# A change to a kernel

A Trainium2 kernel in Tile for eight cores. Each change is traced through the code before it is run; then its result is given, and at the end why.

## The inputs

From the reference program:

~~~python
D_MODEL = 1024
BATCH = 1
SEQ = 512
DEPTH = 2
GRID_W = 64
NA_HEADS = 8
NA_HEAD_DIM = 64
NA_WIDTH = NA_HEADS * NA_HEAD_DIM
NA_WIN_R = 8
NA_WIN_C = 16
DA_HEADS = 4
DA_HEAD_DIM = 64
DA_V_DIM = 2 * DA_HEAD_DIM
DA_WIDTH = DA_HEADS * DA_V_DIM
MIX_WIDTH = NA_WIDTH + DA_WIDTH
IN_COLS = 4 * NA_WIDTH + 4 * DA_WIDTH
Q_BLOCK = 128
T5_BUCKETS = 32
T5_MAX_EXACT = 8
T5_MAX_DIST = 128
NORM_EPS = 1e-6
SUBLN_EPS = 1e-5
kernel_name = "hybrid_natten_diffattn_encoder"
_drawn_inputs = setup_float32
def setup_float32(seed: int = 0) -> dict:
    key = jax.random.key(0)
    ks = jax.random.split(key, 12)
    f32 = jnp.float32
    x = jax.random.normal(ks[0], (BATCH, SEQ, D_MODEL), f32)
    norm_g = 1.0 + 0.01 * jax.random.normal(ks[1], (DEPTH, D_MODEL), f32)
    w_in = jax.random.normal(ks[2], (DEPTH, D_MODEL, IN_COLS), f32) * D_MODEL ** -0.5
    na_rpb = 0.1 * jax.random.normal(ks[3], (DEPTH, NA_HEADS, 2 * NA_WIN_R - 1, 2 * NA_WIN_C - 1), f32)
    lambda_q1 = 0.1 * jax.random.normal(ks[4], (DEPTH, DA_HEAD_DIM), f32)
    lambda_k1 = 0.1 * jax.random.normal(ks[5], (DEPTH, DA_HEAD_DIM), f32)
    lambda_q2 = 0.1 * jax.random.normal(ks[6], (DEPTH, DA_HEAD_DIM), f32)
    lambda_k2 = 0.1 * jax.random.normal(ks[7], (DEPTH, DA_HEAD_DIM), f32)
    subln_g = 1.0 + 0.01 * jax.random.normal(ks[8], (DEPTH, DA_V_DIM), f32)
    t5_table = 0.1 * jax.random.normal(ks[9], (T5_BUCKETS, DA_HEADS), f32)
    w_out = jax.random.normal(ks[10], (DEPTH, MIX_WIDTH, D_MODEL), f32) * MIX_WIDTH ** -0.5
    final_g = 1.0 + 0.01 * jax.random.normal(ks[11], (D_MODEL,), f32)
    return {"x": x, "norm_g": norm_g, "w_in": w_in, "na_rpb": na_rpb,
            "lambda_q1": lambda_q1, "lambda_k1": lambda_k1,
            "lambda_q2": lambda_q2, "lambda_k2": lambda_k2,
            "subln_g": subln_g, "t5_table": t5_table,
            "w_out": w_out, "final_g": final_g}
def setup_float32(seed=0):
    import zlib
    import numpy as np
    out = dict(_drawn_inputs(seed))
    spreads = {}
    factors = {'norm_g': 5.848, 'na_rpb': 7.171, 'lambda_q1': 2.965, 'subln_g': 8.0, 'final_g': 5.654}
    for name, (base, spread) in spreads.items():
        noise = np.random.default_rng([zlib.crc32(name.encode()), seed]).standard_normal(out[name].shape)
        drawn = base * np.exp(spread * noise) if base else spread * noise
        out[name] = __import__('jax').numpy.asarray(drawn.astype(out[name].dtype))
    for name, factor in factors.items():
        out[name] = (out[name] * factor).astype(out[name].dtype)
    return out
def setup_inputs():
    return {k: jnp.asarray(v).astype(jnp.bfloat16) for k, v in setup_float32(0).items()}
~~~

## The kernel

This version passes the check below. Parts that the changes do not touch are left out, as marked.

~~~python
import math
import numpy as np
import ml_dtypes
import concourse.bass as bass
from concourse import mybir
BF = mybir.dt.bfloat16
F16 = mybir.dt.float16
F32 = mybir.dt.float32
F32R = mybir.dt.float32r
ALU = mybir.AluOpType
ACT = mybir.ActivationFunctionType
GROUPS = [list(range(8))]
# ... lines 13 to 32 left out
def _consts():
# ... lines 34 to 43 left out
    perm = np.zeros((128, 128), np.float32)
    for c in range(16):
        for r in range(8):
# ... lines 47 to 54 stand in the diff
        self.alloc, self.uses, self.bias = alloc, uses, bias
# ... lines 56 to 63 stand in the diff
            t.uses.append(alloc)
        for p in t.uses:
            p.users.append(t)
        for d in t.deps:
            d.succ.append(t)
        self.tasks.append(t)
        return t
    def run(self):
        order = list(self.tasks)
# ... lines 73 to 95 stand in the diff
                        st = max(st, d.end + (self.SAME if d.eng == e else self.HOP) + self.LAT.get(d.eng, 0.0))
                    cand = (st, dur, t, e)
                    if best is None or self._better(cand, best):
                        best = cand
# ... lines 100 to 119 stand in the diff
            emitted.append((st, len(emitted), t, e))
        for st, _, t, e in sorted(emitted, key=lambda x: x[:2]):
            if t is None:
                self.filler(e)
# ... lines 124 to 153 left out
def _body(tc, ins, outs):
    nc = tc.nc
    out = outs[0]
    w_in, w_out = ins["w_in"], ins["w_out"]
    oh_d = nc.inline_tensor(_bucket_onehot(), name="c_onehot")
# ... lines 159 to 171 stand in the diff
        ssg = [SB([128, 8, 2], F32, name=f"ssg{a}") for a in range(2)]
        zg = [SB([128, 8, 130], F32, name=f"zg{a}") for a in range(2)]
        shared = [t[:] for t in (*xg, *yg[0], *yg[1], *ssg, *zg)]
        xt = SB([128, 4, 1024], BF, name="xt")
# ... lines 176 to 182 stand in the diff
            "kb": (5, 128, 128), "qb": (4, 256, 128), "vb": (6, 384, 128), "gb": (7, 640, 128),
        }
        wz = SB([128, 512], BF, name="wz")
        nc.vector.memset(wz[:], 0.0)
# ... lines 187 to 210 left out
        pid = nc.partition_id()
        hd = pid // 2
        tp = pid % 2
        def load_w(l, which):
            g, dst, n = wplan[which]
            base = 512 * g
            off = pid * 64 + base if g < 4 else hd * 128 + base
            return nc.sync.dma_start(out=wraw[l][:, :, dst : dst + n], in_=wviews[l][:, :, bass.ds(off, n)])
        def load_wo(l, part):
            if part == 0:
# ... lines 221 to 227 stand in the diff
        nc.gpsimd.dma_start(out=vec[16:18, :], in_=ins["subln_g"][:, :])
        for i, nme in enumerate(("lambda_q1", "lambda_k1", "lambda_q2", "lambda_k2")):
            nc.gpsimd.dma_start(out=vec[18 + i : 19 + i, :], in_=ins[nme].rearrange("(o l) d -> o (l d)", o=1))
# ... lines 231 to 233 left out
        def gather(dst, src):
            sem = next(sem_i)
            inc = cc.remote_dma_broadcast_einops(dst, src, remote_sem=sem, repeat="R p f -> S p R f")
            trig = cc.last_trigger
            cc.wait_inc(sem, inc, acquire=[dst])
            return trig
        idb, flip = cn[:, 0:128], cn[:, 128:256]
        mhalf = SB([128, 4], F32, name="mhalf")
# ... lines 242 to 254 left out
        rrow = [SB([128, 4], F32, name=f"rrow{l}") for l in range(2)]
        rbc = [SB([128, 2, 2, 128], F32, name=f"rbc{l}") for l in range(2)]
        xss = SB([128, 4], F32, name="xss")
        xT = SB([128, 8, 2, 2, 128], F32R, name="xT")
        xTh = SB([128, 8, 2, 2, 128], F16, name="xTh")
# ... lines 260 to 265 stand in the diff
        t5h = SB([32, 1], BF, name="t5h")
        tb = SB([1, 992], BF, name="tb")
        tb_d = dp.tile([1, 992], BF, name="tb_d")
        vt = [SB([128, 4], F32, name=f"vt{i}") for i in range(5)]
# ... lines 270 to 272 left out
        gown = SB([128, 1], F32, name="gown")
# ... lines 274 to 276 left out
        wob = [SB([128, 4, 128], F16, name=f"wob{l}") for l in range(2)]
# ... lines 278 to 307 left out
        x1s = [SB([128, 2, 128], F16, name=f"x1s{a}") for a in range(2)]
        x1h = [SB([128, 2, 128], F16, name=f"x1h{a}") for a in range(2)]
        sqt = [SB([128, 2, 128], BF, name=f"sqt{a}") for a in range(2)]
        sss = [SB([128, 2], F32, name=f"sss{a}") for a in range(2)]
        tot = [SB([128, 2], F32, name=f"tot{a}") for a in range(2)]
        zs = [SB([128, 130], F32, name=f"zs{a}") for a in range(2)]
        zj = SB([128, 128], F32, name="zj")
# ... lines 315 to 329 stand in the diff
            elif e == "V":
                nc.vector.tensor_copy(o, i)
            else:
                nc.gpsimd.tensor_copy(o, i)
        dep_cls = mybir.DependencyInfo(mybir.DependencyClass.Sync, mybir.DependencyReason.DATA)
        warr = {(0, "kb"): 7.7, (0, "qb"): 9.2}
        def dma_chain():
            prev = [None]
            def sp(name, fn, dur, deps=(), ready=0.0, gate=None):
                box = {}
                def emit(e):
                    d = fn()
                    if gate is not None:
                        tc.add_manual_dep(d.ins, gate["trig"].ins.name, dep_cls, reason="load behind the exchange")
                t = add("sp_" + name, {"SP": 0.08}, emit, [*deps, prev[0]], ready)
                prev[0] = t
                return add("d_" + name, {"D": dur}, None, [t], 0.0)
            return sp
# ... lines 348 to 354 stand in the diff
        t_vps = add("vps", {"PE": 0.1}, f, ready=3.4, alloc=p_v, bias=2.0)
        t_gv = add("gv", {"V": 0.08}, lambda e: nc.vector.tensor_copy(gv[:], p_v.tile[:]), [t_vps], uses=[p_v])
# ... lines 357 to 363 stand in the diff
                nc.tensor.matmul(ps[:, 0:n], t5h[:], oh[:, bass.ds(32 - tp * 32 + 512 * i, n)], start=True, stop=True)
            t = add(f"tbp{i}", {"PE": 0.4}, f, [t_t5], ready=4.4, alloc=p)
            tbt.append(
                add(f"tb{i}", {"A": 0.48}, lambda e, i=i, p=p, n=n: nc.scalar.copy(tb[:, 512 * i : 512 * i + n], p.tile[:, 0:n]), [t], uses=[p], bias=4.0)
            )
        def issue_w(l, names):
            ts = None
# ... lines 371 to 396 stand in the diff
                    nc.tensor.transpose(ps[:, k, :], xt[:, b, 128 * k : 128 * k + 128], idb)
            rd = 3.8 + 0.8 * j
            tt = add(f"xt{b}", {"PE": 0.6}, f, ready=rd, alloc=p)
            def f(e, a=a, t=t, p=p):
                nc.vector.tensor_tensor(
                    xT[:, :, a, t, :], p.tile[:], gv[:, 0:8].unsqueeze(2).to_broadcast([128, 8, 128]), ALU.mult
                )
            t_xT[b] = add(f"xT{b}", {"V": 1.135}, f, [tt, t_gv], uses=[p])
            t_xTh[b] = add(
                f"xTh{b}", {"P": 0.98, "A": 1.04}, lambda e, a=a, t=t: copy(e, xTh[:, :, a, t, :], xT[:, :, a, t, :].bitcast(F32)), [t_xT[b]],
# ... lines 407 to 423 stand in the diff
                    nc.tensor.matmul(
                        ps[:, j], rrow[l][:, b : b + 1].to_broadcast([128, 128]), ident[:], is_transpose=True, start=True, stop=True
                    )
            t1 = add(f"rps{l}{blocks[0]}", {"PE": 0.07 * n}, f, [dep, t_id], alloc=p)
# ... lines 428 to 433 left out
        def own_r(l, a, dep):
            return add(
                f"rown{l}{a}", {"V": 0.07}, lambda e: nc.vector.tensor_copy(layers[l].r_own[:, a : a + 1], rrow[l][:, bass.ds(tp * 2 + a, 1)]), [dep]
            )
        def conv(name, lo, dep, ready):
            return add(
                "conv" + name, {"P": 0.98, "A": 1.04, "V": 0.7}, lambda e: copy(e, wt0[:, :, lo : lo + 128], wraw[0][:, :, lo : lo + 128]), dep, ready
            )
        c_kb = conv("kb", 128, [], 7.7)
# ... lines 443 to 449 stand in the diff
            t1 = add(f"nbp{l}", {"PE": 0.15}, f, deps, ready, alloc=p)
            res = []
            for i in range(3):
                def f2(e, i=i):
                    nc.vector.scalar_tensor_tensor(
                        nab[l][:, i], p.tile[:, 0:248].rearrange("p (r c) -> p c r", c=31), -1.0,
                        cn[:, 256 + 31 * i : 287 + 31 * i].unsqueeze(2).to_broadcast([128, 31, 8]), ALU.mult, ALU.max,
                    )
                res.append(add(f"nb{l}{i}", {"V": 0.33}, f2, [t1], uses=[p]))
            return res
# ... lines 460 to 472 stand in the diff
        t1 = add("lamT", {"PE": 0.1}, f, ready=7.5, alloc=p_l)
        def f(e):
            nc.vector.tensor_copy(lam[:], p_l.tile[:, 16:22])
            for l in range(2):
                nc.vector.tensor_scalar(sgn[:, l : l + 1], lam[:, l : l + 1], 1.0 - laminit[l], None, ALU.mult)
            nc.vector.tensor_copy(gown[:], gv[:, bass.ds(pid + 8, 1)])
            nc.vector.memset(lprod[:], 0.0)
            for l in range(2):
# ... lines 481 to 487 stand in the diff
        t1 = add("lamD", {"PE": 0.5}, f, [t_lam], alloc=p_d)
        t2 = add("lexp", {"A": 0.06}, lambda e: nc.scalar.activation(lexp[:], p_d.tile[:], ACT.Exp), [t1], uses=[p_d])
        def f(e):
            for l in range(2):
                nc.vector.tensor_tensor(neglam[:, l : l + 1], lexp[:, 2 * l + 1 : 2 * l + 2], lexp[:, 2 * l : 2 * l + 1], ALU.subtract)
            for l in range(2):
                nc.vector.tensor_scalar(neglam[:, l : l + 1], neglam[:, l : l + 1], -laminit[l], None, ALU.add)
        t_nl = add("neglam", {"V": 0.4}, f, [t2])
        def scale_wo(l, deps):
            return add(
                f"wob{l}", {"P": 1.55, "V": 0.3}, lambda e: (nc.vector if e == "V" else nc.gpsimd).tensor_scalar(wob[l][:], woraw[l][:], sgn[:, l : l + 1], None, ALU.mult), deps
            )
        def asl(tile_, sl):
# ... lines 501 to 507 stand in the diff
            return xTh[:, k, a, t, :] if l == 0 else xg[a][:, k, t, :]
        def own_cols(l, a, k):
            src = xTh[:, k, a] if l == 0 else xg[a][:, k]
            return src.rearrange("p t n -> p (t n)")[:, bass.ds(tp * 128, 128)]
        def mm_T(l, ps, cols, sl):
            for k in range(8):
                nc.tensor.matmul(ps, wt[l][:, k, cols], rhs_T(l, sl, k), start=(k == 0), stop=(k == 7))
        def mm_rows(l, blocks, cols, ps):
            for j, b in enumerate(blocks):
                for k in range(8):
                    nc.tensor.matmul(ps[:, j], lhs_block(l, b, k), wraw[l][:, k, cols], start=(k == 0), stop=(k == 7))
        def mm_q(l, aa, ps):
            if l == 0:
                for k in range(8):
                    rhs = xT[:, k].rearrange("p a t n -> p a (t n)")[:, :, bass.ds(tp * 128, 128)]
                    nc.tensor.matmul(ps, wt0[:, k, 256:384], rhs, start=(k == 0), stop=(k == 7))
            else:
                for k in range(8):
                    nc.tensor.matmul(ps[:, 0], wraw[1][:, k, 256:384], own_cols(1, aa[0], k), start=(k == 0), stop=(k == 7))
        def mm_g(l, aa, ps):
            for j, a in enumerate(aa):
                for k in range(8):
                    nc.tensor.matmul(ps[:, j], own_cols(l, a, k), wraw[l][:, k, 640:768], start=(k == 0), stop=(k == 7))
        def ev_kb(l, sl, view, deps, p):
            n = 256 * (sl.stop - sl.start)
            def f(e):
                nc.vector.tensor_tensor(asl(layers[l].kT_b[:], sl), view(), rbc[l][:, sl], ALU.mult)
            return add(f"evkb{l}{sl.start}", {"V": 0.07 + 0.00104 * n}, f, deps, uses=[p])
        def ev_qa(l, sl, view, deps, p):
# ... lines 537 to 543 left out
            t2 = add(
                f"evka{l}{sl.start}", {"V": d}, lambda e: nc.vector.tensor_tensor(asl(s.kT_a[:], sl), view()[64:128], rbc[l][64:128, sl], ALU.mult), deps, uses=[p]
            )
            return [t1, t2]
        def ev_qb(l, sl, view, deps, p):
            n = 128 * (sl.stop - sl.start)
            def f(e):
                rb = rbc[l][:].rearrange("p a t n -> p a (t n)")[:, sl, bass.ds(tp * 128, 128)]
                nc.vector.scalar_tensor_tensor(layers[l].qT_b[:, sl], view(), -0.125, rb, ALU.mult, ALU.mult)
            return add(f"evqb{l}{sl.start}", {"V": 0.07 + 0.00104 * n}, f, deps, uses=[p])
        def ev_rows(name, l, dst, blocks, view, deps, p):
# ... lines 555 to 568 left out
        def gate_a(l, sl, deps):
# ... lines 570 to 572 left out
            t2 = add(f"thb{l}", {"V": 0.07 + 0.016 * n}, lambda e: nc.vector.tensor_scalar(s.tha[:, sl], s.tha[:, sl], 0.5, 0.5, ALU.mult, ALU.add), [t1])
            return add(f"ga{l}", {"V": 0.07 + 0.035 * n}, lambda e: nc.vector.tensor_tensor(s.ga[:, sl], s.tha[:, sl], s.vg_a[:, sl, 64:128], ALU.mult), [t2])
        def gate_b(l, aa, view, deps, p):
# ... lines 576 to 578 left out
            def f(e):
                for j, a in enumerate(aa):
                    if e == "A":
                        nc.scalar.activation(s.gr[:, a], view()[:, j], ACT.Copy, scale=s.r_own[:, a : a + 1])
                    else:
                        nc.vector.tensor_scalar(s.gr[:, a], view()[:, j], s.r_own[:, a : a + 1], None, ALU.mult)
            t1 = add(f"gr{l}{aa[0]}", {"A": 0.255 * n, "V": 0.2 * n}, f, deps, uses=[p])
            t2 = add(f"thg{l}{aa[0]}", {"A": 0.2 + 0.06 * n}, lambda e: nc.scalar.activation(s.thb[:, sl], s.gr[:, sl], ACT.Tanh, scale=0.5), [t1])
            return add(
                f"gb{l}{aa[0]}", {"V": 0.07 + 0.13 * n}, lambda e: nc.vector.scalar_tensor_tensor(s.gb[:, sl], s.thb[:, sl], 1.0, s.gr[:, sl], ALU.add, ALU.mult), [t2]
            )
        def side_keys(l, deps):
            v = layers[l].vg_a
            def f(e):
                copy(e, vx[64:128, 1:4, :], v[64:128, 0:3, 0:64])
                copy(e, vx[0:64, 0:3, :], v[0:64, 1:4, 0:64])
            return add(f"vx{l}", {"P": 0.57, "V": 0.3}, f, deps)
        def na_steps(l, i, R):
            s, a, t = layers[l], i % 2, i // 2
# ... lines 598 to 604 stand in the diff
                key0, n = 128 * i - 64 + lo, hi - lo
                keys = s.kT_a[:].rearrange("p b n -> p (b n)")[:, key0 : key0 + n]
                nc.tensor.matmul(ps[:, lo:hi], s.qT_a[:, a, t, :], keys, start=True, stop=True)
# ... lines 608 to 618 left out
            def D(e):
                pt = ptile(pD, [128, 2, 128], F16, "napt")
# ... lines 621 to 630 left out
            def G(e):
                nc.vector.scalar_tensor_tensor(
                    s.yp[a][:, 128 + 64 * t : 192 + 64 * t], pF.tile[:], st[:, 3:4], s.ga[:, i, :], ALU.mult, ALU.mult
                )
            return add(nm + "G", {"V": 0.2}, G, [tF, tR, *R["ga"]], uses=[pF])
# ... lines 636 to 645 stand in the diff
                    ps = ptile(pA, [128, 512], F32, "dalg")
                    nc.tensor.matmul(
                        ps[:], s.qT_b[64 * h : 64 * h + 64, a, :], s.kT_b[64 * h : 64 * h + 64].rearrange("p b n -> p (b n)"),
# ... lines 649 to 661 left out
                def D(e, p=p, pD=pD):
                    pt = ptile(pD, [128, 4, 128], F16, "dapt")
# ... lines 664 to 690 left out
            tP = add(nm + "P", {"P": 0.51}, lambda e: nc.gpsimd.tensor_tensor(st[:, 11:12], st[:, 10:11], mhalf[:, 0:1], ALU.pow), [tQ])
# ... lines 692 to 694 left out
        def exchange(name, dst, src, deps, dur):
            box = {}
            def f(e):
                box["trig"] = gather(dst, src)
# ... lines 699 to 715 stand in the diff
            def emit(e):
                d = fn()
                tc.add_manual_dep(d.ins, box["trig"].ins.name, dep_cls, reason="load behind the exchange")
            t = add("sp_" + name, {"SP": 0.08}, emit, [t1, *deps])
            return add("d_" + name, {"D": dur}, None, [t])
        both = slice(0, 2)
        order = (0, 2, 1, 3)
# ... lines 723 to 748 stand in the diff
        def attention(l, R):
            gd = [da_steps(l, a, R) for a in range(2)]
            gn = [na_steps(l, i, R) for i in range(4)]
            return [y_steps(l, a, gd[a], [gn[a], gn[2 + a]]) for a in range(2)]
        ag_y0 = attention(0, R0)
        ld[(1, "gb")] = gated_load("y01", "w1gb", lambda: load_w(1, "gb"), 1.456)
        nc_l1 = add(
# ... lines 756 to 761 left out
            ready=13.0,
        )
        t_fg = add("fg", {"P": 0.53}, lambda e: nc.gpsimd.dma_start(out=fg[:], in_=ins["final_g"][:].partition_broadcast(128)), [nc_l1])
        brw = add("d_braw1", {"D": 0.4}, None, [nc_l1])
        t_nb.append(na_bias(1, [brw], 0.0))
        s1 = layers[1]
# ... lines 768 to 774 stand in the diff
                for h in range(4):
                    nc.tensor.matmul(ps[:], wob[0][:, h], y[:, 2 * h : 2 * h + 2, 0:128], start=(h == 0), stop=False)
                for t in range(2):
# ... lines 778 to 789 stand in the diff
                    nc.tensor.matmul(ps[:, t : t + 1], sqt[a][:, t], ones_b[:], start=True, stop=True)
            t4 = add(f"sps{a}", {"PE": 0.12}, f, [t3], alloc=pS)
# ... lines 792 to 829 stand in the diff
        t_wob1 = scale_wo(1, [ld[("wo1", 0)], t_lam])
        ag_y1 = attention(1, R1)
# ... lines 832 to 847 stand in the diff
                            zs[a][:, 64 * t : 64 * t + 64].bitcast(F16), p.tile[:], fg[:], ALU.mult
                        ), [t1, t_fg], uses=[p],
                    )
                )
# ... lines 852 to 864 stand in the diff
                    if e == "V":
                        nc.vector.tensor_scalar(ob[a][t][:], src, fs[a][:, 2 + t : 3 + t], None, ALU.mult)
                    else:
                        nc.scalar.activation(ob[a][t][:], src, ACT.Copy, scale=fs[a][:, 2 + t : 3 + t])
                t6 = add(f"ob{a}{t}", {"V": 0.4, "A": 1.04}, f, [t5_, ag])
                def f(e, a=a, t=t):
                    b = 2 * t + a
                    nc.sync.dma_start(
                        out=out[0].rearrange("(r c) d -> c r d", c=64)[16 * b : 16 * b + 16], in_=ob[a][t][:].rearrange("p r n -> p (r n)")
                    )
# ... lines 875 to 878 left out
~~~

## The check

Each version is built for the chip and then run in the instruction-level simulator with its race detector on. The run must end, and the outputs must be finite and agree with the reference within bounds. A version can fail by a data race, a semaphore race, a deadlock, NaN or inf, wrong values, a read of memory that it has not written, or a refusal by the build. The simulator fills memory that was never written with NaN and refuses most reads of bytes that still belong to an earlier tile. Tile gives a tile its slot at its first write; tiles of one tag take their slots in the order in which the code first writes them, while other ready work may be reordered; a deadlock over slots is found when the kernel is built. The race detector takes semaphore waits and drains, with what follows from them, as order. Queue order serves between TensorE's matmuls and transposes, except in the row-tile case below; on another engine it does not order a compute instruction's write after an earlier compute instruction's read, whatever the distance. It also counts as data races, when nothing orders them, two engines on one PSUM bank and 32-partition quadrant, reads included; two matmuls from different row tiles of one tiling mode into one bank and quadrant; and two Pool instructions in which different Q7 cores both read or both write the same 16 partitions, the cores being counted from each operand's start partition. A wait on an engine's compute instruction covers its earlier compute instructions. Most reads of SBUF or PSUM bytes last written under another tensor's name are refused, padding included.

## Change 1, to the kernel above

~~~diff
--- before.py
+++ after.py
@@ -47,8 +47,8 @@
             perm[(7 - r) * 16 + 15 - c, c * 8 + r] = 1.0
     return np.concatenate([eye, perm, m, np.zeros((128, 3), np.float32)], 1).astype(ml_dtypes.bfloat16)
 class Psum:
-    def __init__(self, tag):
-        self.tag, self.users, self.tile = tag, [], None
+    def __init__(self):
+        self.bank, self.users, self.tile = None, [], None
 class Task:
     def __init__(self, name, engs, fn, deps, ready, alloc, uses, bias):
         self.name, self.engs, self.fn, self.deps, self.ready = name, engs, fn, deps, ready
@@ -56,8 +56,11 @@
         self.succ, self.prio, self.start, self.end, self.eng = [], 0.0, None, None, None
 class Planner:
     HOP, SAME, LAT = 0.14, 0.07, {"D": 0.75}
-    def __init__(self, slots, filler, fill_ns):
-        self.tasks, self.slots, self.filler, self.fill_ns = [], slots, filler, fill_ns
+    def __init__(self, banks, filler, fill_ns):
+        self.tasks, self.banks, self.filler, self.fill_ns = [], [[] for _ in range(banks)], filler, fill_ns
+    def _bank_free(self, b):
+        ends = [u.end for p in self.banks[b][-1:] for u in p.users]
+        return None if any(e is None for e in ends) else max(ends, default=0.0)
     def add(self, name, engs, fn=None, deps=(), ready=0.0, alloc=None, uses=(), bias=0.0):
         t = Task(name, dict(engs), fn, [d for d in deps if d is not None], ready, alloc, list(uses), bias)
         if alloc is not None:
@@ -73,23 +76,19 @@
         for t in reversed(self._topo(order)):
             t.prio = min(t.engs.values()) + t.bias + max((c.prio + self.HOP for c in t.succ), default=0.0)
         free = {}
-        held = {tag: [] for tag in self.slots}
         left = set(order)
         emitted = []
         while left:
             best = None
+            frees = [(f, b) for b, f in enumerate(map(self._bank_free, range(len(self.banks)))) if f is not None]
             for t in left:
                 if any(d.end is None for d in t.deps):
                     continue
                 slot_at = 0.0
                 if t.alloc is not None:
-                    tag = t.alloc.tag
-                    live = held[tag]
-                    if len(live) >= self.slots[tag]:
-                        ends = [max(u.end for u in p.users) for p in live if all(u.end is not None for u in p.users)]
-                        if not ends:
-                            continue
-                        slot_at = min(ends) + self.HOP
+                    if not frees:
+                        continue
+                    slot_at = min(frees)[0] + self.HOP
                 for e, dur in t.engs.items():
                     st = max(t.ready, free.get(e, 0.0), slot_at)
                     for d in t.deps:
@@ -100,20 +99,14 @@
             assert best is not None, "no step can run: " + ", ".join(t.name for t in left)
             st, dur, t, e = best
             if t.alloc is not None:
-                live = held[t.alloc.tag]
-                if len(live) >= self.slots[t.alloc.tag]:
-                    done = [p for p in live if all(u.end is not None for u in p.users)]
-                    live.remove(min(done, key=lambda p: max(u.end for u in p.users)))
-                live.append(t.alloc)
+                t.alloc.bank = min(frees)[1]
+                self.banks[t.alloc.bank].append(t.alloc)
             if e == "PE" and self.filler is not None:
                 at = free.get("PE", 0.4)
                 n = int((st - at - 0.1) / self.fill_ns)
-                for tag, cap in self.slots.items():
-                    live = [p for p in held[tag] if p is not t.alloc]
-                    busy = [p for p in live if any(u.end is None or u.end + self.HOP > at for u in p.users)]
-                    if n > 0 and len(busy) < cap - (t.alloc is not None and t.alloc.tag == tag and len(live) == cap and 0):
-                        emitted.append((at + 0.01, len(emitted), None, (tag, n)))
-                        break
+                idle = [b for f, b in sorted(frees) if f + self.HOP <= at and not (t.alloc is not None and t.alloc.bank == b)]
+                if n > 0 and idle:
+                    emitted.append((at + 0.01, len(emitted), None, (idle[0], n)))
             t.start, t.end, t.eng = st, st + dur, e
             free[e] = t.end
             left.remove(t)
@@ -159,13 +152,10 @@
     cn_d = nc.inline_tensor(_consts(), name="c_consts")
     with (
         tc.sbuf_pool(name="const", bufs=1) as cp,
-        tc.psum_pool(name="mm", bufs=2) as pmm,
-        tc.psum_pool(name="lg", bufs=2) as plg,
-        tc.psum_pool(name="pt", bufs=2) as ppt,
-        tc.psum_pool(name="po", bufs=2) as ppo,
+        tc.psum_pool(name="ps", bufs=1) as pp,
         tc.tile_pool(name="dr", bufs=1, space=bass.MemoryType.DRAM) as dp,
     ):
-        pools = {"mm": pmm, "lg": plg, "pt": ppt, "po": ppo}
+        banks = [pp.tile([128, 512], F32, name=f"bank{i}") for i in range(8)]
         SB = cp.tile
         xg = [SB([128, 8, 2, 128], F16, name=f"xg{a}") for a in range(2)]
         yg = [[SB([128, 8, 256], F16, name=f"yg{l}{a}") for a in range(2)] for l in range(2)]
@@ -176,7 +166,7 @@
         x_cr = ins["x"][0].rearrange("(r c) d -> c r d", c=64)
         wraw = [SB([128, 8, 768], BF, name=f"wraw{l}") for l in range(2)]
         woraw = [SB([128, 4, 128], BF, name=f"woraw{l}") for l in range(2)]
-        woz = [SB([128, 2, 8, 128], BF, name=f"woz{l}") for l in range(2)]
+        woz = [SB([128, 8, 128], BF, name=f"woz{l}") for l in range(2)]
         wviews = [w_in[l].rearrange("(k p) c -> p k c", p=128) for l in range(2)]
         wplan = {
             "qa": (0, 0, 64), "ka": (1, 64, 64), "va": (2, 512, 64), "ga": (3, 576, 64),
@@ -221,7 +211,7 @@
                 return nc.sync.dma_start(out=woraw[l][:], in_=w_out[l, 512:1024].rearrange("(k p) c -> p k c", p=128))
             h = part - 1
             return nc.sync.dma_start(
-                out=woz[l][64 * h : 64 * h + 64, h], in_=w_out[l, 0:512].rearrange("(k p) c -> p k c", p=64)
+                out=woz[l][64 * h : 64 * h + 64], in_=w_out[l, 0:512].rearrange("(k p) c -> p k c", p=64)
             )
         load_w(0, "kb")
         load_w(0, "qb")
@@ -260,6 +250,7 @@
         wt0 = SB([128, 8, 384], F32R, name="wt0")
         wt = [wt0, wraw[1]]
         junk = SB([128, 1024], BF, name="junk")
+        rj = SB([128, 8], F32, name="rj")
         nab = [SB([128, 3, 31, 8], BF, name=f"nab{l}") for l in range(2)]
         db = SB([128, 528], BF, name="db")
         dbr = SB([128, 528], BF, name="dbr")
@@ -315,15 +306,21 @@
         fs = [SB([128, 4], F32, name=f"fs{a}") for a in range(2)]
         ob = [[SB([128, 8, 128], BF, name=f"ob{a}{t}") for t in range(2)] for a in range(2)]
         def filler(what):
-            tag, n = what
-            ps = pools[tag].tile([128, 512], F32, name="fillps", tag=tag)
+            b, n = what
             for _ in range(n):
-                nc.tensor.matmul(ps[:], wz[:, 0:128], wz[:], start=True, stop=True)
-        pl = Planner({"mm": 2, "lg": 2, "pt": 2, "po": 2}, filler, 0.45)
+                nc.tensor.matmul(banks[b][:], wz[:, 0:128], wz[:], start=True, stop=True)
+        pl = Planner(8, filler, 0.42)
         add = pl.add
         def ptile(p, shape, dt, name):
-            p.tile = pools[p.tag].tile(shape, dt, name=name, tag=p.tag)
-            return p.tile
+            v = banks[p.bank][0 : shape[0], :]
+            if dt in (BF, F16):
+                v = v.bitcast(dt)
+            v = v[:, 0 : math.prod(shape[1:])]
+            if len(shape) > 2:
+                names = "abcd"[: len(shape) - 1]
+                v = v.rearrange(f"p ({' '.join(names)}) -> p {' '.join(names)}", **dict(zip(names[1:], shape[2:])))
+            p.tile = v
+            return v
         def copy(e, o, i):
             if e == "A":
                 nc.scalar.copy(o, i)
@@ -348,7 +345,7 @@
         sp = dma_chain()
         ld = {}
         t_id = add("id", {"V": 0.24}, lambda e: (nc.vector.tensor_copy(ident[:], idb), nc.vector.tensor_copy(idh[:], idb)), ready=3.4)
-        p_v = Psum("po")
+        p_v = Psum()
         def f(e):
             ps = ptile(p_v, [128, 16], BF, "vps")
             nc.tensor.transpose(ps[:], vec[0:16, :], idb[0:16, 0:16])
@@ -357,7 +354,7 @@
         t_t5 = add("t5h", {"V": 0.1}, lambda e: nc.vector.tensor_copy(t5h[:], t5[:, bass.ds(hd, 1)]), ready=4.0)
         tbt = []
         for i in range(2):
-            p = Psum("lg")
+            p = Psum()
             n = (512, 480)[i]
             def f(e, i=i, p=p, n=n):
                 ps = ptile(p, [1, 512], F32, "tbp")
@@ -371,26 +368,24 @@
             for n_ in names:
                 ts = sp(f"w{l}{n_}", lambda l=l, n_=n_: load_w(l, n_), 1.456 if len(n_) and n_[1] == "b" else 0.728)
                 ld[(l, n_)] = ts
-        pre = add("dma_busy", {"D": 8.2})
+        pre = add("dma_busy", {"D": 8.4})
         issue_w(0, ["vb"])
         d_tbw = sp("tbw", lambda: nc.sync.dma_start(out=tb_d[:], in_=tb[:]), 0.01, tbt)
-        issue_w(0, ["qa", "ka"])
+        issue_w(0, ["qa", "ka", "va"])
         tba = tb_d[:]
         d_dbr = sp(
             "dbr", lambda: nc.sync.dma_start(out=dbr[:], in_=bass.AP(tba.tensor, tba.offset, [[64, 8], [1, 16], [1, 528]])),
             0.39, [d_tbw],
         )
-        issue_w(0, ["va", "ga", "gb"])
-        t_z0 = add("woz0", {"V": 1.07}, lambda e: nc.vector.memset(woz[0][:].bitcast(F32), 0.0), ready=9.0)
-        t_z1 = add("woz1", {"V": 1.07}, lambda e: nc.vector.memset(woz[1][:].bitcast(F32), 0.0), ready=20.0)
+        issue_w(0, ["ga", "gb"])
         for part in range(3):
-            ld[("wo0", part)] = sp(f"wo0{part}", lambda part=part: load_wo(0, part), 0.728, [t_z0] if part else [])
+            ld[("wo0", part)] = sp(f"wo0{part}", lambda part=part: load_wo(0, part), 0.728)
         issue_w(1, ["kb", "qa", "ka", "qb", "vb", "va", "ga"])
         gates = {}
         t_xT, t_xTh, t_sq = {}, {}, {}
         for j, b in enumerate((0, 2, 1, 3)):
             a, t = b % 2, b // 2
-            p = Psum("pt")
+            p = Psum()
             def f(e, b=b, p=p):
                 ps = ptile(p, [128, 8, 128], BF, "xps")
                 for k in range(8):
@@ -407,17 +402,32 @@
                 ready=5.2,
             )
             t_sq[b] = add(
-                f"sq{b}", {"A": 1.04}, lambda e, b=b: nc.scalar.activation(junk[:], xt[:, b, :], ACT.Square, accum_out=xss[:, b : b + 1]), ready=rd, bias=1.0
+                f"sq{b}", {"A": 1.04}, lambda e, b=b: nc.scalar.activation(junk[:], xt[:, b, :], ACT.Square, scale=1.0 / 32, accum_out=xss[:, b : b + 1]), ready=rd, bias=1.0
             )
         allx = list(t_xT.values())
         allxh = list(t_xTh.values())
         def r_steps(name, dst, src, i, deps):
             n = src.shape[1]
-            t1 = add(name + "ts", {"V": 0.07}, lambda e: nc.vector.tensor_scalar(vt[i][:, 0:n], src, 1.0 / 1024, 1e-6, ALU.mult, ALU.add), deps)
-            return add(name + "pow", {"P": 0.62}, lambda e: nc.gpsimd.tensor_tensor(dst, vt[i][:, 0:n], mhalf[:, 0:n], ALU.pow), [t1])
+            t1 = add(name + "ts", {"V": 0.07}, lambda e: nc.vector.tensor_scalar(vt[i][:, 0:n], src, 1e-6, None, ALU.add), deps)
+            return r_pow(name, dst, i, [t1])
+        def r_pow(name, dst, i, deps):
+            n = dst.shape[1]
+            return add(name + "pow", {"P": 0.66}, lambda e: nc.gpsimd.tensor_tensor(dst, vt[i][:, 0:n], mhalf[:, 0:n], ALU.pow), deps)
+        def r_gathered(name, dst, src, i, deps):
+            ts = []
+            for t in range(2):
+                ts.append(
+                    add(
+                        f"{name}red{t}", {"V": 0.1},
+                        lambda e, t=t: nc.vector.tensor_tensor_reduce(
+                            rj[:, 4 * t : 4 * t + 4], src[:, 0:4, t], src[:, 4:8, t], 1.0, 1e-6, ALU.add, ALU.add, vt[i][:, t : t + 1]
+                        ), deps,
+                    )
+                )
+            return r_pow(name, dst, i, ts)
         def rbc_steps(l, blocks, dep):
             n = len(blocks)
-            p = Psum("pt")
+            p = Psum()
             def f(e):
                 ps = ptile(p, [128, 4, 128], F32, "rps")
                 for j, b in enumerate(blocks):
@@ -443,7 +453,7 @@
         c_qb = conv("qb", 256, [], 9.2)
         c_qa = conv("qa", 0, [ld[(0, "qa")], ld[(0, "ka")]], 0.0)
         def na_bias(l, deps, ready):
-            p = Psum("lg")
+            p = Psum()
             def f(e):
                 ps = ptile(p, [128, 264], F32, "fps")
                 nc.tensor.matmul(ps[:, 0:248], flip, braw[l][:], start=True, stop=True)
@@ -460,13 +470,13 @@
         t_nb = [na_bias(0, [], 5.5)]
         t_db = []
         for lo in (0, 264):
-            p = Psum("lg")
+            p = Psum()
             def f(e, lo=lo, p=p):
                 ps = ptile(p, [128, 264], F32, "dfps")
                 nc.tensor.matmul(ps[:], flip, dbr[:, lo : lo + 264], start=True, stop=True)
             t1 = add(f"dbp{lo}", {"PE": 0.15}, f, [d_dbr], alloc=p)
             t_db.append(add(f"db{lo}", {"A": 0.27, "V": 0.33}, lambda e, lo=lo, p=p: copy(e, db[:, lo : lo + 264], p.tile[:]), [t1], uses=[p]))
-        p_l = Psum("po")
+        p_l = Psum()
         def f(e):
             ps = ptile(p_l, [128, 22], BF, "vps2")
             nc.tensor.transpose(ps[:], vec[:], idb[0:22, 0:22])
@@ -481,7 +491,7 @@
                 sl = slice(64 * l, 64 * l + 64)
                 nc.vector.tensor_tensor(lprod[sl, 2 * l : 2 * l + 2], lam[sl, 2:6:2], lam[sl, 3:6:2], ALU.mult)
         t_lam = add("lam", {"V": 0.7}, f, [t1, t_gv], uses=[p_l])
-        p_d = Psum("po")
+        p_d = Psum()
         def f(e):
             ps = ptile(p_d, [128, 4], F32, "dps")
             nc.tensor.matmul(ps[:], ones_f[:], lprod[:], start=True, stop=True)
@@ -501,7 +511,7 @@
             return tile_.rearrange("p (t a) n -> p a t n", a=2)[:, sl]
         def rhs_T(l, sl, k):
             if l == 0:
-                return xT[:, k].rearrange("p a t n -> p (a t n)")
+                return xT[:, k, sl.start].rearrange("p t n -> p (t n)")
             return xg[sl.start][:, k].rearrange("p t n -> p (t n)")
         def lhs_block(l, b, k):
             a, t = b % 2, b // 2
@@ -598,7 +608,7 @@
             kind = (0, 1, 1, 2)[i]
             lo, hi = ((64, 248), (0, 248), (0, 248), (0, 192))[i]
             ls, st, pts, p = na_ls[i], na_st[i], na_pts[i], pna[i]
-            pA, pD, pF = Psum("lg"), Psum("pt"), Psum("po")
+            pA, pD, pF = Psum(), Psum(), Psum()
             nm = f"N{l}{i}"
             def A(e):
                 ps = ptile(pA, [128, 512], F32, "nalg")
@@ -636,10 +646,10 @@
         def da_steps(l, a, R):
             s, st, oc, oj = layers[l], da_st[a], da_oc[a], da_oj[a]
             off = 16 - 16 * a
-            pO = Psum("po")
+            pO = Psum()
             tCs, tFs = [], []
             for h in range(2):
-                pA, pD = Psum("lg"), Psum("pt")
+                pA, pD = Psum(), Psum()
                 ls, p, pts = da_ls[a][h], da_p[a][h], da_pts[a][h]
                 nm = f"D{l}{a}{h}"
                 def A(e, h=h, pA=pA):
@@ -699,17 +709,19 @@
             t1 = add("snd" + name, {"P": 0.12}, f, deps, bias=4.0 if name in ("y00", "y10") else 1.0)
             gates[name] = (t1, box)
             return add("ag" + name, {"D": dur}, None, [t1], bias=0.0)
+        yts = {}
         def y_steps(l, a, gd, gn):
             s = layers[l]
             cps = []
             for j, deps in ((1, gn), (0, [gd])):
-                p = Psum("pt")
+                p = Psum()
                 sl = slice(128 * j, 128 * j + 128)
                 def f(e, p=p, sl=sl):
                     ps = ptile(p, [128, 128], F16, "yt")
                     nc.tensor.transpose(ps[:], s.yp[a][:, sl], idh[:])
                 t1 = add(f"yt{l}{a}{j}", {"PE": 0.1}, f, deps, alloc=p)
                 cps.append(add(f"yc{l}{a}{j}", {"V": 0.14, "A": 0.2}, lambda e, p=p, sl=sl: copy(e, s.ys[a][:, sl], p.tile[:]), [t1], uses=[p]))
+            yts[l, a] = cps
             return exchange(f"y{l}{a}", yg[l][a][:], s.ys[a][:], cps, 1.456)
         def gated_load(gate, name, fn, dur, deps=()):
             t1, box = gates[gate]
@@ -723,26 +735,34 @@
         R0 = {}
         def v4(p):
             return lambda: p.tile[:].rearrange("p (a t n) -> p a t n", t=2, n=128)
-        p = Psum("mm")
-        t1 = add("kb0", {"PE": 1.8}, lambda e, p=p: mm_T(0, ptile(p, [128, 512], F32, "kbps")[:], slice(128, 256), both), [c_kb, *allx], alloc=p)
+        def halves(name, dur, shape, fn, deps):
+            p = Psum()
+            t = None
+            for a in range(2):
+                def f(e, a=a):
+                    if a == 0:
+                        ptile(p, shape, F32, name)
+                    fn(a, p.tile)
+                t = add(f"{name}{a}", {"PE": dur}, f, [t, *deps[a]], alloc=p if a == 0 else None, uses=[p] if a else [])
+            return p, t
+        xTa = [[t_xT[a], t_xT[a + 2]] for a in range(2)]
+        xTha = [[t_xTh[a], t_xTh[a + 2]] for a in range(2)]
+        p, t1 = halves("kb0", 1.05, [128, 512], lambda a, ps: mm_T(0, ps[:, 256 * a : 256 * a + 256], slice(128, 256), slice(a, a + 1)), [[c_kb, *xTa[a]] for a in range(2)])
         e_kb = ev_kb(0, both, v4(p), [t1, t_rbc0], p)
-        p = Psum("mm")
-        t1 = add("qb0", {"PE": 1.0}, lambda e, p=p: mm_q(0, (0, 1), ptile(p, [128, 2, 128], F32, "qbps")[:]), [c_qb, *allx], alloc=p)
+        p = Psum()
+        t1 = add("qb0", {"PE": 1.05}, lambda e, p=p: mm_q(0, (0, 1), ptile(p, [128, 2, 128], F32, "qbps")), [c_qb, *allx], alloc=p)
         e_qb = ev_qb(0, both, lambda p=p: p.tile[:], [t1, t_rbc0], p)
         R0["qb"] = [[e_kb, e_qb]] * 2
-        p = Psum("mm")
-        t1 = add("vb0", {"PE": 1.9}, lambda e, p=p: mm_rows(0, order, slice(384, 512), ptile(p, [128, 4, 128], F32, "vbps")), [ld[(0, "vb")], *allxh], alloc=p)
+        p, t1 = halves("vb0", 1.05, [128, 4, 128], lambda a, ps: mm_rows(0, (a, a + 2), slice(384, 512), ps[:, 2 * a : 2 * a + 2]), [[ld[(0, "vb")], *xTha[a]] for a in range(2)])
         R0["vb"] = [ev_rows("evvb", 0, layers[0].v_b, order, lambda p=p: p.tile[:], [t1, t_r0], p)]
-        p = Psum("mm")
-        t1 = add("qka0", {"PE": 1.8}, lambda e, p=p: mm_T(0, ptile(p, [128, 512], F32, "qkps")[:], slice(0, 128), both), [c_qa, *allx], alloc=p)
+        p, t1 = halves("qka0", 1.05, [128, 512], lambda a, ps: mm_T(0, ps[:, 256 * a : 256 * a + 256], slice(0, 128), slice(a, a + 1)), [[c_qa, *xTa[a]] for a in range(2)])
         R0["qa"] = ev_qa(0, both, v4(p), [t1, t_rbc0], p)
-        p = Psum("mm")
-        t1 = add("vga0", {"PE": 1.9}, lambda e, p=p: mm_rows(0, order, slice(512, 640), ptile(p, [128, 4, 128], F32, "vaps")), [ld[(0, "va")], ld[(0, "ga")], *allxh], alloc=p)
+        p, t1 = halves("vga0", 1.05, [128, 4, 128], lambda a, ps: mm_rows(0, (a, a + 2), slice(512, 640), ps[:, 2 * a : 2 * a + 2]), [[ld[(0, "va")], ld[(0, "ga")], *xTha[a]] for a in range(2)])
         e_va = ev_rows("evva", 0, layers[0].vg_a, order, lambda p=p: p.tile[:], [t1, t_r0], p)
         R0["va"] = [e_va, side_keys(0, [e_va])]
         R0["ga"] = [gate_a(0, slice(None), [e_va])]
-        p = Psum("mm")
-        t1 = add("gb0", {"PE": 1.0}, lambda e, p=p: mm_g(0, (0, 1), ptile(p, [128, 2, 128], F32, "gbps")), [ld[(0, "gb")], *allxh], alloc=p)
+        p = Psum()
+        t1 = add("gb0", {"PE": 1.05}, lambda e, p=p: mm_g(0, (0, 1), ptile(p, [128, 2, 128], F32, "gbps")), [ld[(0, "gb")], *allxh], alloc=p)
         ro = [own_r(0, a, t_r0) for a in range(2)]
         R0["gb"] = [[gate_b(0, (0, 1), lambda p=p: p.tile[:], [t1, *ro], p)]] * 2
         t_wob0 = scale_wo(0, [ld[("wo0", 0)], t_lam])
@@ -768,7 +788,7 @@
         R1 = {"qb": [None, None], "vb": [], "qa": [], "va": [], "ga": [], "gb": [None, None]}
         kbs = []
         for a in range(2):
-            p = Psum("mm")
+            p = Psum()
             def f(e, a=a, p=p):
                 ps = ptile(p, [128, 2, 128], F32, "x1ps")
                 y = yg[0][a]
@@ -778,12 +798,12 @@
                     nc.tensor.matmul(ps[:, t], xt[:, 2 * t + a, bass.ds(pid * 128, 128)], idb, start=False, stop=False)
                 for r in range(8):
                     for t in range(2):
-                        nc.tensor.matmul(ps[:, t], woz[0][:, t, r], y[:, r, 128:256], start=False, stop=(r == 7 and t == 1))
-            t1 = add(f"op0{a}", {"PE": 1.6}, f, [ag_y0[a], t_wob0, ld[("wo0", 1)], ld[("wo0", 2)], t_z0, t_lam], alloc=p)
+                        nc.tensor.matmul(ps[:, t], woz[0][64 * t : 64 * t + 64, r], y[64 * t : 64 * t + 64, r, 128:256], start=False, stop=(r == 7 and t == 1))
+            t1 = add(f"op0{a}", {"PE": 1.4}, f, [ag_y0[a], t_wob0, ld[("wo0", 1)], ld[("wo0", 2)], t_lam], alloc=p)
             t2 = add(f"x1h{a}", {"V": 0.39}, lambda e, a=a, p=p: nc.vector.tensor_scalar(x1h[a][:], p.tile[:], gown[:], None, ALU.mult), [t1], uses=[p])
             ag_x = exchange(f"x{a}", xg[a][:].rearrange("p k t n -> p k (t n)"), x1h[a][:].rearrange("p t n -> p (t n)"), [t2], 1.456)
-            t3 = add(f"sq1{a}", {"A": 0.27}, lambda e, a=a, p=p: nc.scalar.activation(sqt[a][:], p.tile[:], ACT.Square), [t1, t2], uses=[p], bias=0.5)
-            pS = Psum("po")
+            t3 = add(f"sq1{a}", {"A": 0.27}, lambda e, a=a, p=p: nc.scalar.activation(sqt[a][:], p.tile[:], ACT.Square, scale=1.0 / 32), [t1, t2], uses=[p], bias=0.5)
+            pS = Psum()
             def f(e, a=a, pS=pS):
                 ps = ptile(pS, [128, 2], F32, "sps")
                 for t in range(2):
@@ -792,38 +812,31 @@
             t5_ = add(f"sss{a}", {"V": 0.07}, lambda e, a=a, pS=pS: nc.vector.tensor_copy(sss[a][:], pS.tile[:]), [t4], uses=[pS])
             ag_s = exchange(f"s{a}", ssg[a][:], sss[a][:], [t5_], 0.03)
             add(f"x1s{a}", {"A": 0.27, "V": 0.34}, lambda e, a=a, p=p: copy(e, x1s[a][:], p.tile[:]), [t3], uses=[p])
-            t6 = add(f"red{a}", {"V": 0.09}, lambda e, a=a: nc.vector.reduce_sum(tot[a][:], ssg[a][:].rearrange("p r t -> p t r"), axis=mybir.AxisListType.X), [ag_s])
-            t_r1 = r_steps(f"r1{a}", rrow[1][:].rearrange("p (t a) -> p a t", a=2)[:, a], tot[a][:], a, [t6])
+            t_r1 = r_gathered(f"r1{a}", rrow[1][:].rearrange("p (t a) -> p a t", a=2)[:, a], ssg[a], a, [ag_s])
             t_rb1 = rbc_steps(1, (a, 2 + a), t_r1)
             sl = slice(a, a + 1)
             blocks = (a, 2 + a)
-            pK, pV, pQ = Psum("mm"), Psum("po"), Psum("lg")
-            def f(e, sl=sl, pK=pK):
-                ps = ptile(pK, [128, 2, 256], F32, "kqps")
-                mm_T(1, ps[:, 0], slice(128, 256), sl)
-                mm_T(1, ps[:, 1], slice(0, 128), sl)
-            t1 = add(f"kq1{a}", {"PE": 1.8}, f, [ag_x, ld[(1, "kb")], ld[(1, "qa")], ld[(1, "ka")]], alloc=pK)
-            kbs.append(ev_kb(1, sl, lambda pK=pK: pK.tile[:, 0].rearrange("p (a t n) -> p a t n", a=1, t=2), [t1, t_rb1], pK))
-            R1["qa"] += ev_qa(1, sl, lambda pK=pK: pK.tile[:, 1].rearrange("p (a t n) -> p a t n", a=1, t=2), [t1, t_rb1], pK)
-            def f(e, a=a, pQ=pQ):
-                ps = ptile(pQ, [128, 2, 1, 128], F32, "qgps")
-                mm_q(1, (a,), ps[:, 0])
-                mm_g(1, (a,), ps[:, 1])
-            t1 = add(f"qg1{a}", {"PE": 1.0}, f, [ag_x, ld[(1, "qb")], ld[(1, "gb")]], alloc=pQ)
-            R1["qb"][a] = [ev_qb(1, sl, lambda pQ=pQ: pQ.tile[:, 0], [t1, t_rb1], pQ)]
-            ro = own_r(1, a, t_r1)
-            R1["gb"][a] = [gate_b(1, (a,), lambda pQ=pQ: pQ.tile[:, 1], [t1, ro], pQ)]
-            def f(e, blocks=blocks, pV=pV):
-                ps = ptile(pV, [128, 2, 2, 128], F32, "vvps")
-                mm_rows(1, blocks, slice(384, 512), ps[:, 0])
-                mm_rows(1, blocks, slice(512, 640), ps[:, 1])
-            t1 = add(f"vv1{a}", {"PE": 1.9}, f, [ag_x, ld[(1, "vb")], ld[(1, "va")], ld[(1, "ga")]], alloc=pV)
-            R1["vb"].append(ev_rows("evvb", 1, s1.v_b, blocks, lambda pV=pV: pV.tile[:, 0], [t1, t_r1], pV))
-            e_va = ev_rows("evva", 1, s1.vg_a, blocks, lambda pV=pV: pV.tile[:, 1], [t1, t_r1], pV)
+            def proj(name, dur, shape, fn, deps):
+                p = Psum()
+                return p, add(f"{name}1{a}", {"PE": dur}, lambda e: fn(ptile(p, shape, F32, name)), [ag_x, *deps], alloc=p)
+            pv = lambda p: (lambda: p.tile[:].rearrange("p (a t) n -> p a t n", a=1))
+            p, t1 = proj("kb", 1.07, [128, 2, 128], lambda ps, sl=sl: mm_T(1, ps.rearrange("p t n -> p (t n)"), slice(128, 256), sl), [ld[(1, "kb")]])
+            kbs.append(ev_kb(1, sl, pv(p), [t1, t_rb1], p))
+            p, t1 = proj("qb", 0.55, [128, 1, 128], lambda ps, a=a: mm_q(1, (a,), ps), [ld[(1, "qb")]])
+            R1["qb"][a] = [ev_qb(1, sl, lambda p=p: p.tile[:], [t1, t_rb1], p)]
+            p, t1 = proj("qka", 1.07, [128, 2, 128], lambda ps, sl=sl: mm_T(1, ps.rearrange("p t n -> p (t n)"), slice(0, 128), sl), [ld[(1, "qa")], ld[(1, "ka")]])
+            R1["qa"] += ev_qa(1, sl, pv(p), [t1, t_rb1], p)
+            p, t1 = proj("vb", 1.07, [128, 2, 128], lambda ps, b=blocks: mm_rows(1, b, slice(384, 512), ps), [ld[(1, "vb")]])
+            R1["vb"].append(ev_rows("evvb", 1, s1.v_b, blocks, lambda p=p: p.tile[:], [t1, t_r1], p))
+            p, t1 = proj("va", 1.07, [128, 2, 128], lambda ps, b=blocks: mm_rows(1, b, slice(512, 640), ps), [ld[(1, "va")], ld[(1, "ga")]])
+            e_va = ev_rows("evva", 1, s1.vg_a, blocks, lambda p=p: p.tile[:], [t1, t_r1], p)
             R1["va"].append(e_va)
             R1["ga"].append(gate_a(1, slice(a, 4, 2), [e_va]))
+            p, t1 = proj("g", 0.55, [128, 1, 128], lambda ps, a=a: mm_g(1, (a,), ps), [ld[(1, "gb")]])
+            ro = own_r(1, a, t_r1)
+            R1["gb"][a] = [gate_b(1, (a,), lambda p=p: p.tile[:], [t1, ro], p)]
         for part in range(3):
-            ld[("wo1", part)] = gated_load("s1", f"wo1{part}", lambda part=part: load_wo(1, part), 0.728, [t_z1])
+            ld[("wo1", part)] = gated_load("s1", f"wo1{part}", lambda part=part: load_wo(1, part), 0.728)
         R1["va"].append(side_keys(1, list(R1["va"])))
         for a in range(2):
             R1["qb"][a] += kbs
@@ -832,16 +845,16 @@
         for a in range(2):
             zdeps = []
             for t in range(2):
-                p = Psum("mm")
+                p = Psum()
                 def f(e, a=a, t=t, p=p):
                     ps = ptile(p, [128, 128], F32, "x2ps")
                     y = yg[1][a]
                     for r in range(8):
-                        nc.tensor.matmul(ps[:], y[:, r, 128:256], woz[1][:, t, r], start=(r == 0), stop=False)
+                        nc.tensor.matmul(ps[:], y[64 * t : 64 * t + 64, r, 128:256], woz[1][64 * t : 64 * t + 64, r], start=(r == 0), stop=False)
                     for h in range(4):
                         nc.tensor.matmul(ps[:], y[:, 2 * h + t, 0:128], wob[1][:, h], start=False, stop=False)
                     nc.tensor.matmul(ps[:], x1s[a][:, t], idh[:], start=False, stop=True)
-                t1 = add(f"op1{a}{t}", {"PE": 0.8}, f, [ag_y1[a], t_wob1, ld[("wo1", 1)], ld[("wo1", 2)]], alloc=p)
+                t1 = add(f"op1{a}{t}", {"PE": 0.8}, f, [ag_y1[a], t_wob1, ld[("wo1", 1)], ld[("wo1", 2)], *[c.deps[0] for c in yts[1, 1]]], alloc=p)
                 zdeps.append(
                     add(
                         f"zs{a}{t}", {"V": 0.2}, lambda e, a=a, t=t, p=p: nc.vector.tensor_tensor(
@@ -852,13 +865,12 @@
                 zdeps.append(
                     add(
                         f"zq{a}{t}", {"A": 0.26}, lambda e, a=a, t=t, p=p: nc.scalar.activation(
-                            zj[:], p.tile[:], ACT.Square, accum_out=zs[a][:, 128 + t : 129 + t]
+                            zj[:], p.tile[:], ACT.Square, scale=1.0 / 32, accum_out=zs[a][:, 128 + t : 129 + t]
                         ), [t1], uses=[p],
                     )
                 )
             ag = exchange(f"z{a}", zg[a][:], zs[a][:], zdeps, 1.48)
-            t4 = add(f"fred{a}", {"V": 0.09}, lambda e, a=a: nc.vector.reduce_sum(fs[a][:, 0:2], zg[a][:, :, 128:130].rearrange("p r t -> p t r"), axis=mybir.AxisListType.X), [ag])
-            t5_ = r_steps(f"fr{a}", fs[a][:, 2:4], fs[a][:, 0:2], 2 + a, [t4])
+            t5_ = r_gathered(f"fr{a}", fs[a][:, 2:4], zg[a][:, :, 128:130], 2 + a, [ag])
             for t in range(2):
                 def f(e, a=a, t=t):
                     src = zg[a][:, :, 64 * t : 64 * t + 64].bitcast(F16)
~~~

### Trace

1. Hunks in order.
 - `Psum` and `Planner`: four tagged pools of two slots become eight banks, chosen by `_bank_free`; the filler now names a bank.
 - `_body`: one pool `ps` holds `bank0` to `bank7`, each [128, 512] F32. `ptile` returns views of a bank.
 - `woz` shrinks from [128, 2, 8, 128] to [128, 8, 128]. `load_wo` and the memsets `t_z0` and `t_z1` follow it.
 - New `rj`. The RMS sums use `scale=1.0 / 32`, `r_gathered` and `r_pow`.
 - Load order: `va` moves ahead of `dbr`.
 - `rhs_T` for layer 0 takes one `sl.start`; `halves` splits four projections.
 - Layer 0's output projection `op0` uses 64-partition slices of `woz` and `y`.
 - Layer 1's projections are split by `proj`.
 - `op1` uses 64-partition slices and waits for `yts`. `zq` and the final norm use the new scaling.

2. Bank bookkeeping. Eight tiles of 512 × 4 = 2048 bytes are eight banks of 2 KiB, which is all of PSUM. The first allocation has `ends` empty, so `default=0.0` and `min(frees)[1]` is bank 0. Once appended, bank 0 reports None while any user lacks an `end`, so the next allocation takes bank 1. A middle trip reuses the bank whose last user ended earliest. In `halves`, the second task has `uses=[p]`, so the bank is not free between the two halves. Could a filler overwrite a live bank? `idle` requires `f + self.HOP <= at` and excludes `t.alloc.bank`; `frees` leaves out banks with unfinished users. Emission is sorted by start, so the filler comes after the old readers. Closed.

3. `ptile` shapes. For the `xps` tile, 8 × 128 = 1024 BF elements equal 2048 bytes after `bitcast`. `kb0` has 512 F32, exactly a bank. `vps` takes 16 BF columns. All views belong to one tensor name per bank, so the check's rule on bytes written under another name is met across reuse. Does a reader read columns its own step did not write? `tbp1` writes `0:n` with n = 480 and `p.tile[:, 0:n]` reads 480. `fps` writes 248 and `0:248` is read. Closed.

4. `halves`, `kb0`. For a = 0, `ps[:, 0:256]`, with `xT[:, k, 0]` viewed as [128, 256]; for a = 1, `ps[:, 256:512]`. Each half is a complete k = 0..7 chain, with `start` at k = 0 and `stop` at k = 7. The second `start` clears the has_written bits of the whole bank, and the Trainium skill's PSUM page says such a clear removes bits, not data. The first chain is already finished, so nothing is lost. `vb0` writes blocks (0, 2) into j = 0, 1, then (1, 3) into 2, 3, which agrees with `order = (0, 2, 1, 3)`. Late binding is safe: `f(e, a=a)` pins a, and `p`, `fn` are locals of each call.

5. RMS arithmetic. (x/32)² is x²/1024, so the former factor `1.0 / 1024` is carried in the squares, and `1e-6` is added once, in `r_steps` or as the fourth argument of `tensor_tensor_reduce`. For the gathers, `src[:, 0:4, t]` plus `src[:, 4:8, t]` covers all eight cores. Destination `rj[:, 4t : 4t+4]` is F32 [128, 4], in SBUF with its inputs, all starting at partition 0. `dst.shape[1]` is 2 in both gathered uses, matching the two columns of `vt[i]`. The meaning of the positional arguments is not printed; read as scale, initial value, two operators and accumulator, they fit.

6. `woz` writers. Part 1 writes partitions 0–63 and part 2 writes 64–127, each as [64, 8, 128] from rows `64k + p`. Is any byte read that the removed memset used to supply? All 128 partitions × 8 × 128 are now loaded, and `op0` depends on `ld[("wo0", 1)]` and `ld[("wo0", 2)]`. No zero padding is read. The removed memset leaves no wait behind: the `[t_z0]` and `[t_z1]` dependencies go with it. Closed.

7. `op0` in detail. `ps` is [128, 2, 128] F32: 1 KiB in a single bank `banks[p.bank]`, with both t halves side by side. First, four K = 128 matmuls with `wob` write `ps[:]`, with `start` at h = 0. Two K = 128 residual matmuls follow. Then:
`nc.tensor.matmul(ps[:, t], woz[0][64 * t : 64 * t + 64, r], y[64 * t : 64 * t + 64, r, 128:256], ...)`.
 - r = 0, t = 0: operands on partitions 0–63, so the row position is 0, K = 64, M = 128; the output is columns 0–127 on all four quadrants.
 - r = 0, t = 1: operands on 64–127, row position 64; output columns 128–255 of the same bank, all four quadrants.
 - r = 3 repeats the pair, and r = 7, t = 1 ends it with `stop=True`. Sixteen matmuls alternate between the two row positions.

8. Does anything order the t = 0 matmul before the t = 1 matmul? Both are in one `f`, issued back to back on TensorE, with no read by another engine between them. The Trainium skill's TensorE page takes the row position from where the operands start in SBUF and lets matmuls on distinct row groups run concurrently. Its PSUM page says different row tiles cannot access one bank at the same time, that software must synchronise them, and that two such writes into one bank and quadrant raise the collision error (silently wrong sums at 1–2 columns). Here there are 128 columns. Tile gives two TensorE instructions queue order only, which does not suffice across row tiles. The check says the same: queue order serves between TensorE's matmuls and transposes, "except in the row-tile case below". Disjoint columns do not help, since the conflict is counted by bank and quadrant.

9. Could the two matmuls belong to different tiling modes, which would take them outside the rule? Both are 64 rows by 128 columns, one mode at rows 0 and 64. Before the change, `woz[0][:, t, r]` held zeros in the other 64 partitions, so each matmul was K = 128 and covered the whole array. The memset therefore also served to keep one row position. The suspicion stands: a conflict inside one bank.

10. Other row-tile uses. `op1` takes a separate `Psum()` for each t, and its loop over r stays on one row position; its K = 128 matmuls are another mode. A bank passing from t = 0 to t = 1 would need `zs` and `zq` to read it first. The attention logits `s.qT_b[64 * h : ...]` also use rows 0 and 64, but each h has its own `pA`; reuse of a bank follows a read by another engine, which Tile orders with semaphores. Neither repeats the fault.

11. `yts` deps. `yts[1, 1]` is filled by `attention(1, R1)` before `op1` is added, and `c.deps[0]` is the transpose task. Those transposes do not depend on `op1`, so there is no cycle. The layer 1 `proj` calls each write one complete group per bank, and `pv` views [128, 2, 128] as (a t) with a = 1, which fits.

12. Weighing. Nothing printed points to a build refusal, a cycle over banks or unwritten bytes. The certain fault is in `op0`: for both a and every r, row tiles 0 and 64 write one bank with only queue order between them, on any schedule the planner chooses. The remaining doubt is the unseen argument order of `tensor_tensor_reduce`. The forecast is a data race reported as a PSUM conflict between TensorE matmuls.

Verdict before the run: it fails with a data race (chance of passing: 5 in 100).

### Result

The version failed with a data race.

~~~text
concourse.bass_interp.WorkerRaceCondition: Worker process crashed during simulation: 1 (exit code 1), 2 (exit code 1), 3 (exit code 1), 4 (exit code 1), 6 (exit code 1), 7 (exit code 1)
Worker 1 raised bass_rust.PsumBankConflict: PSUM bank conflict (core 0): PE WRITE(bank0_104) and the earlier PE WRITE(bank0_104) both use PSUM bank 0, partitions 0-31, and nothing orders them: the earlier instruction is PE instruction #439 and engine PE is only synchronized with PE instructions through #417. PSUM collision: two Tensor Engine matmuls from different row tiles (stationary operands at SBUF partitions 0 and 64, tiling mode 64x128) write the same PSUM bank quadrant (partitions 0-127 and 0-127) without ordering. The PE array runs different row tiles of one tiling mode concurrently; o [cut]
Prior Instruction I-680 :  PE Matmult out=[dt.float32@bank0_104_set:[[512, 128], [1, 128]]] in=[dt.float16@yg00_114_set+128:[[2048, 64], [1, 128]], dt.bfloat16@woz0_127_set:[[1024, 64], [1, 128]]] start_tensor_calc=False stop_tensor_calc=False tile_size=(64, 128) tile_position=(0, 0) ldweights=False  layer=timed_kernel
Current Instruction I-681 :  PE Matmult out=[dt.float32@bank0_104_set+128:[[512, 128], [1, 128]]] in=[dt.float16@yg00_114_set+131200:[[2048, 64], [1, 128]], dt.bfloat16@woz0_127_set+65536:[[1024, 64], [1, 128]]] start_tensor_calc=False stop_tensor_calc=False tile_size=(64, 128) tile_position=(64, 0) ldweights=False  layer=timed_kernel
Prior Instruction Traceback:
File "kernel.py", line 146, in kernel
_body(tc, ins, outs)
File "kernel.py", line 889, in _body
pl.run()
File "kernel.py", line 118, in run
t.fn(e)
File "kernel.py", line 801, in f
nc.tensor.matmul(ps[:, t], woz[0][64 * t : 64 * t +
~~~

## Trying a fix

Step 8 found this. I-680 (position (0, 0)) and I-681 ((64, 0)), both mode 64x128, are op0's t = 0 and t = 1 `woz` matmuls in bank 0. A repair must give each t its own bank; `woz` then stays unpadded. The message's explanation is cut.

~~~diff
--- before.py
+++ after.py
@@ -789,19 +789,19 @@
         kbs = []
         for a in range(2):
-            p = Psum()
-            def f(e, a=a, p=p):
-                ps = ptile(p, [128, 2, 128], F32, "x1ps")
-                y = yg[0][a]
-                for h in range(4):
-                    nc.tensor.matmul(ps[:], wob[0][:, h], y[:, 2 * h : 2 * h + 2, 0:128], start=(h == 0), stop=False)
-                for t in range(2):
-                    nc.tensor.matmul(ps[:, t], xt[:, 2 * t + a, bass.ds(pid * 128, 128)], idb, start=False, stop=False)
-                for r in range(8):
-                    for t in range(2):
-                        nc.tensor.matmul(ps[:, t], woz[0][64 * t : 64 * t + 64, r], y[64 * t : 64 * t + 64, r, 128:256], start=False, stop=(r == 7 and t == 1))
-            t1 = add(f"op0{a}", {"PE": 1.4}, f, [ag_y0[a], t_wob0, ld[("wo0", 1)], ld[("wo0", 2)], t_lam], alloc=p)
-            t2 = add(f"x1h{a}", {"V": 0.39}, lambda e, a=a, p=p: nc.vector.tensor_scalar(x1h[a][:], p.tile[:], gown[:], None, ALU.mult), [t1], uses=[p])
+            pX = [Psum() for _ in range(2)]
+            t1 = []
+            for t in range(2):
+                def f(e, a=a, t=t, p=pX[t]):
+                    ps = ptile(p, [128, 128], F32, "x1ps")
+                    y = yg[0][a]
+                    for h in range(4):
+                        nc.tensor.matmul(ps[:], wob[0][:, h], y[:, 2 * h + t, 0:128], start=(h == 0), stop=False)
+                    nc.tensor.matmul(ps[:], xt[:, 2 * t + a, bass.ds(pid * 128, 128)], idb, start=False, stop=False)
+                    for r in range(8):
+                        nc.tensor.matmul(ps[:], woz[0][64 * t : 64 * t + 64, r], y[64 * t : 64 * t + 64, r, 128:256], start=False, stop=(r == 7))
+                t1.append(add(f"op0{a}{t}", {"PE": 0.7}, f, [ag_y0[a], t_wob0, ld[("wo0", 1)], ld[("wo0", 2)], t_lam], alloc=pX[t]))
+            t2 = add(f"x1h{a}", {"V": 0.39}, lambda e, a=a, pX=pX: [nc.vector.tensor_scalar(x1h[a][:, t], pX[t].tile[:], gown[:], None, ALU.mult) for t in range(2)], t1, uses=pX)
             ag_x = exchange(f"x{a}", xg[a][:].rearrange("p k t n -> p k (t n)"), x1h[a][:].rearrange("p t n -> p (t n)"), [t2], 1.456)
-            t3 = add(f"sq1{a}", {"A": 0.27}, lambda e, a=a, p=p: nc.scalar.activation(sqt[a][:], p.tile[:], ACT.Square, scale=1.0 / 32), [t1, t2], uses=[p], bias=0.5)
+            t3 = add(f"sq1{a}", {"A": 0.27}, lambda e, a=a, pX=pX: [nc.scalar.activation(sqt[a][:, t], pX[t].tile[:], ACT.Square, scale=1.0 / 32) for t in range(2)], [*t1, t2], uses=pX, bias=0.5)
             pS = Psum()
             def f(e, a=a, pS=pS):
@@ -812,5 +812,5 @@
             t5_ = add(f"sss{a}", {"V": 0.07}, lambda e, a=a, pS=pS: nc.vector.tensor_copy(sss[a][:], pS.tile[:]), [t4], uses=[pS])
             ag_s = exchange(f"s{a}", ssg[a][:], sss[a][:], [t5_], 0.03)
-            add(f"x1s{a}", {"A": 0.27, "V": 0.34}, lambda e, a=a, p=p: copy(e, x1s[a][:], p.tile[:]), [t3], uses=[p])
+            add(f"x1s{a}", {"A": 0.27, "V": 0.34}, lambda e, a=a, pX=pX: [copy(e, x1s[a][:, t], pX[t].tile[:]) for t in range(2)], [t3], uses=pX)
             t_r1 = r_gathered(f"r1{a}", rrow[1][:].rearrange("p (t a) -> p a t", a=2)[:, a], ssg[a], a, [ag_s])
             t_rb1 = rbc_steps(1, (a, 2 + a), t_r1)
~~~

Each bank now receives 64-row matmuls from one position only; before another position reuses it, `x1h`, `sq1` and `x1s` have read it and Tile makes TensorE wait. The new risk is one more held bank of eight while layer 1's six projections wait for their scales, which might leave the planner without a step. The first fault also hid the `tensor_tensor_reduce` calls of `r_gathered` and everything later. Both risks look moderate. Chance of passing: 77 in 100.

The patched version passed the check.

The run confirms that separate banks for `op0{a}0` and `op0{a}1` cure the fault, with race-free operation and agreeing values in the simulator; the patched version was not run on a chip. "A repair must give each t its own bank" is too strong: a semaphore order between the two positions would also do. Given up are the shared bank and the `wob` matmuls that covered both t at once. No other place to mend shows.

## Why change 1 failed

The deciding rule stands in the check and in the Trainium skill's PSUM page: different row tiles of one mode may not write one bank and quadrant unordered. Before the change, `woz[0][:, t, r]` spanned 128 partitions, so no row tiles arose; its zeroed halves kept the result right. A chip would be harmed: the skill measured error 1004 for such writes at four or more fp32 columns, and here there are 128 (this kernel not run on a chip).

The trace in hindsight. Steps 7 to 9 decided it.

Two side statements are false. Step 5 puts `1e-6` "as the fourth argument" of `tensor_tensor_reduce`; the fourth is `1.0` and `1e-6` is the fifth. Step 11 says the `proj` calls "each write one complete group per bank"; `vb` and `va` run `mm_rows` over two blocks, hence two groups of eight matmuls, one after the other.

Step 5 guessed the meaning of the arguments. The patched version keeps those calls and passes, which settles the doubt for the simulator only. Step 10 on the logits leans on partly left-out lines; the patched version keeps them too. No second fault showed.

To carry over. When zero-padded 128-partition matmul operands are cut to 64-partition slices, check that matmuls at rows 0 and 64 do not write one PSUM bank and quadrant with only queue order between them, disjoint columns included.
